# A change to a kernel

A Trainium2 kernel in Tile. Each change is traced through the code before it is run; then its result is given, and at the end why.

## The inputs

From the reference program:

~~~python
D_MODEL = 1024
BATCH = 1
SEQ = 256
DEPTH = 1
CTX_LEN = 256
GRID_W = 64
F_GROUPS = 4
F_GROUP_DIM = 128
F_DIM = F_GROUPS * F_GROUP_DIM
NQK_HEADS = 4
NV_HEADS = 8
DK = 128
DV = 128
QK_DIM = NQK_HEADS * DK
V_DIM = NV_HEADS * DV
QKV_DIM = 2 * QK_DIM + V_DIM
CONV_K = 3
CHUNK = 64
BETA_OFF = QKV_DIM
A_OFF = BETA_OFF + 2 * NV_HEADS
GDN_IN_COLS = A_OFF + 2 * NV_HEADS
Z_OFF = GDN_IN_COLS
F_OFF = Z_OFF + V_DIM
GA_OFF = F_OFF + F_DIM
GB_OFF = GA_OFF + D_MODEL
IN_COLS = GB_OFF + D_MODEL
N_EXPERTS = 32
TOP_K = 4
D_EXPERT = D_MODEL
SWIGLU_ALPHA = 1.702
SWIGLU_LIMIT = 7.0
MOE_BLOCK = 128
EPS = 1e-6
kernel_name = 'hybrid_fnet_gdn_moe_dit_block'
_drawn_inputs = setup_inputs
def setup_inputs(seed: int = 0) -> dict:
    key = jax.random.key(seed)
    ks = jax.random.split(key, 32)
    D = D_MODEL
    nrm = lambda k, shape, s: jax.random.normal(k, shape, jnp.float32) * s
    dt = jnp.exp(jax.random.uniform(ks[11], (DEPTH, 2, NV_HEADS), jnp.float32, math.log(1e-3), math.log(1e-1)))
    return {
        'x': nrm(ks[0], (BATCH, SEQ, D), 1.0),
        'c': nrm(ks[1], (BATCH, D), 1.0),
        'ctx': nrm(ks[2], (BATCH, CTX_LEN, D), 1.0),
        'c_ctx': nrm(ks[3], (D,), 1.0),
        'w_mod': nrm(ks[4], (DEPTH, D, 6 * D), 0.5 * D ** -0.5),
        'b_mod': nrm(ks[5], (DEPTH, 6 * D), 0.02),
        'norm1_g': 1.0 + nrm(ks[6], (DEPTH, D), 0.05),
        'norm2_g': 1.0 + nrm(ks[7], (DEPTH, D), 0.05),
        'w_in': nrm(ks[8], (DEPTH, D, IN_COLS), D ** -0.5),
        'conv_w': nrm(ks[9], (DEPTH, CONV_K, CONV_K, QKV_DIM), 1.0 / CONV_K),
        'a_log': jnp.log(jax.random.uniform(ks[10], (DEPTH, 2, NV_HEADS), jnp.float32, 1.0, 16.0)),
        'dt_bias': dt + jnp.log(-jnp.expm1(-dt)),
        'gdn_norm_g': 1.0 + nrm(ks[12], (DEPTH, DV), 0.05),
        'w_fourier_out': nrm(ks[13], (DEPTH, F_DIM, D), F_DIM ** -0.5),
        'w_gdn_out': nrm(ks[14], (DEPTH, V_DIM, D), V_DIM ** -0.5),
        'w_merge_out': nrm(ks[15], (DEPTH, D, D), D ** -0.5),
        'w_router': nrm(ks[16], (DEPTH, D, N_EXPERTS), D ** -0.5),
        'b_router': nrm(ks[17], (DEPTH, N_EXPERTS), 0.01),
        'w_gate': nrm(ks[18], (DEPTH, N_EXPERTS, D, D_EXPERT), D ** -0.5),
        'b_gate': nrm(ks[19], (DEPTH, N_EXPERTS, D_EXPERT), 0.01),
        'w_up': nrm(ks[20], (DEPTH, N_EXPERTS, D, D_EXPERT), D ** -0.5),
        'b_up': nrm(ks[21], (DEPTH, N_EXPERTS, D_EXPERT), 0.01),
        'w_down': nrm(ks[22], (DEPTH, N_EXPERTS, D_EXPERT, D), D_EXPERT ** -0.5),
        'b_down': nrm(ks[23], (DEPTH, N_EXPERTS, D), 0.01),
        'final_norm_g': 1.0 + nrm(ks[24], (D,), 0.05),
    }
def setup_inputs(seed=0):
    import zlib
    import numpy as np
    out = dict(_drawn_inputs(seed))
    spreads = {}
    factors = {'ctx': 4.506,
     'c_ctx': 5.917,
     'norm1_g': 3.125,
     'gdn_norm_g': 6.589,
     'b_router': 40.194,
     'b_gate': 64.0,
     'b_up': 64.0,
     'b_down': 64.0,
     'norm2_g': 6.104}
    for name, (base, spread) in spreads.items():
        noise = np.random.default_rng([zlib.crc32(name.encode()), seed]).standard_normal(out[name].shape)
        drawn = base * np.exp(spread * noise) if base else spread * noise
        out[name] = __import__('jax').numpy.asarray(drawn.astype(out[name].dtype))
    for name, factor in factors.items():
        out[name] = (out[name] * factor).astype(out[name].dtype)
    return out
~~~

## The kernel

This version passes the check below. Parts that the changes do not touch are left out, as marked.

~~~python
from contextlib import ExitStack
from itertools import chain
import numpy as np
import concourse.bass as bass
import concourse.tile as tile
from concourse import mybir
from concourse._compat import with_exitstack
F32 = mybir.dt.float32
F32R = mybir.dt.float32r
U32 = mybir.dt.uint32
I32 = mybir.dt.int32
AF = mybir.ActivationFunctionType
ALU = mybir.AluOpType
AX = mybir.AxisListType
PSUM = bass.MemoryType.PSUM
D = 1024
EPS = 1e-6
DK = 128
NE = 32
CAP = 64
NOV = 15
NPG = 13
NPG2 = 4
NEAR = 4
FT = ((0, 0, 1, 1, 0, 0, 0, 1, 0, 0, 0, 0, 0, 0, 1, 0), 13)
MODB = (0, 2, 0, 1, 1, 3, 1, 0, 2, 2, 2, 2)
EP = 1
FP = 1
AG = ((2, 2), (2, 1))
ZV = (0, 0, 1, 0, 0, 0, 0, 0)
NKR = 2
BP = (1, 2)
EN1 = 'GG'
EN2 = 'VV'
NZ = 1
FS = (1, 1, 1, 1, 1, 1, 2, 3, 1, 3, 3, 3, 3, 2, 0, 2)
KOFF, QOFF, VOFF, BOFF, ZOFF, FOFF, GAOFF, GBOFF = 512, 0, 1024, 2048, 2080, 3104, 3616, 4640
_C = {}
_o = 0
for _n, _w in (("ident", 128), ("before", 128), ("ones", 1), ("iota", 64), ("pid", 1),
               ("mle", 128), ("mge", 128), ("mgt", 128), ("mlt", 128), ("par0", 1), ("par1", 1), ("cgt", 64), ("clt", 64), ("ceq", 64),
               ("cle", 64), ("cge", 64), ("ev", 1), ("od", 1), ("sel", 32), ("cc", 128), ("sc", 128), ("cl", 1024)):
    _C[_n] = (_o, _w)
    _o += _w
NCST = _o
NKEPT, NEARLY = _C["mle"][0], _C["cl"][0]
def _constants():
    a = np.zeros((128, NCST), np.float32)
    def put(n, v):
        o, w = _C[n]
        a[:, o:o + w] = v
    t = np.arange(128)[:, None]
    i = np.arange(128)[None, :]
    same = (t // 64) == (i // 64)
    put("ident", t == i)
    put("mle", same & (t <= i))
    put("mge", same & (t >= i))
    put("mgt", same & (t > i))
    put("mlt", same & (t < i))
    put("par0", t < 64)
    put("par1", t >= 64)
    j = np.arange(64)[None, :]
    tl = t % 64
    put("cgt", tl > j)
    put("clt", tl < j)
    put("cle", tl <= j)
    put("ceq", tl == j)
    put("cge", tl >= j)
    put("ev", (t // 32) % 2 == 0)
    put("od", (t // 32) % 2 == 1)
    put("sel", (t % 32) == np.arange(32)[None, :])
    put("before", t < i)
    put("ones", 1.0)
    put("iota", np.broadcast_to(j, (128, 64)))
    put("pid", t % 32)
    pos = np.arange(256)
    ang = 2.0 * np.pi * ((pos[:, None] * pos[None, :]) % 256) / 256.0
    cs = np.concatenate([np.cos(ang), np.sin(ang)], axis=1) / 16.0
    put("cl", cs.reshape(2, 128, 512).transpose(1, 0, 2).reshape(128, 1024))
    ang = 2.0 * np.pi * ((t * i) % 128) / 128.0
    put("cc", np.cos(ang) / np.sqrt(128.0))
    put("sc", -np.sin(ang) / np.sqrt(128.0))
    return a
@with_exitstack
def hybrid_block(es: ExitStack, tc: tile.TileContext, cst, x, c, ctx, c_ctx, w_mod, b_mod, norm1_g, norm2_g, w_in,
                 conv_w, a_log, dt_bias, gdn_norm_g, w_fourier_out, w_gdn_out, w_merge_out, w_router, b_router,
                 w_gate, b_gate, w_up, b_up, w_down, b_down, final_norm_g, out):
    nc = tc.nc
    V, A, G, PE, SP = nc.vector, nc.scalar, nc.gpsimd, nc.tensor, nc.sync
    mm = PE.matmul
    cp = es.enter_context(tc.tile_pool(name="cp", bufs=1))
    pg = es.enter_context(tc.tile_pool(name="pg", bufs=NPG))
    t1 = es.enter_context(ExitStack())
    tmp = t1.enter_context(tc.tile_pool(name="tmp", bufs=2))
    ring = es.enter_context(ExitStack())
    rg = ring.enter_context(tc.tile_pool(name="rg", bufs=3, side="right"))
    ps = t1.enter_context(tc.tile_pool(name="ps", bufs=1, space=PSUM))
    _nb = {"pj": 2, "pf": 2, "sc": 4}
    _tb = {"a": 3, "b": 2, "bv": 2, "rr": 2, "ye": 2, "ff": 3, "mr": 1}
    def P(tag):
        return ps.tile([128, 512], F32, name="ps_" + tag, tag=tag, bufs=_nb[tag])
    def T(tag):
        return tmp.tile([128, 512], F32, name=tag, tag=tag, bufs=_tb[tag])
    def sm(name, *shape):
        return cp.tile([128, *shape], F32, name=name)
    def smt(name, *shape):
        return tmp.tile([128, *shape], F32, name=name, bufs=1)
    def page(name, dtype=F32, tag="pg"):
        return pg.tile([128, 2048], dtype, name=name, tag=tag, bufs=NPG if tag == "pg" else 2)
    def load(src, name, tag="pg"):
        t_ = page(name, tag=tag)
        n = src.shape[1]
        SP.dma_start(out=t_.rearrange("p (a b) -> p a b", a=n), in_=src)
        return t_.rearrange("p (a b) -> p a b", a=n)
    def kview(w):
        return w.rearrange("(k p) n -> p k n", p=128)
    def bc3(ap, a, b):
        return ap.rearrange("p (o n) -> p o n", o=1).broadcast_to([128, a, b])
    last_raw = [None]
    def raw_tile(src):
        r = rg.tile([128, 1024], F32, name="raw", tag="raw", bufs=3)
        last_raw[0] = SP.dma_start(out=r.rearrange("p (k n) -> p k n", k=src.shape[1]), in_=src).ins
        return r
    def wsplit(src, eng, r=None):
        k = src.shape[1]
        r = r or raw_tile(src)
        hi = rg.tile([128, 1024], F32R, name="hi", tag="hi", bufs=3)
        lo = rg.tile([128, 1024], F32R, name="lo", tag="lo", bufs=3)
        A.copy(hi, r)
        eng.tensor_tensor(out=lo, in0=r, in1=hi.bitcast(F32), op=ALU.subtract)
        return [v.rearrange("p (k n) -> p k n", k=k) for v in (hi, lo)]
    def mm3(out_, pairs, start=True, stop=True):
        n = len(pairs)
        for i, ((sh_, sl_), (mh_, ml_)) in enumerate(pairs):
            mm(out_, sh_, mh_, start=start and i == 0, stop=False)
            mm(out_, sh_, ml_, start=False, stop=False)
            mm(out_, sl_, mh_, start=False, stop=stop and i == n - 1)
    x0_pg = load(x[0].rearrange("(t p) d -> p t d", p=128), "x0_pg")
    ctx_pg = load(ctx[0].rearrange("(t p) d -> p t d", p=128), "ctx_pg")
    cs, cs1 = sm("cs", NKEPT), smt("cs1", NEARLY - NKEPT)
    rows = T("b")
    rows_a, rows_b, rows_c = rows[:, 0:128], rows[0:16, 128:256], rows[0:40, 256:384]
    cw_rows = conv_w[0].rearrange("a b (j p) -> (a b j) p", p=128)
    A.dma_start(out=rows_c[0:8, :], in_=c[0].rearrange("(k p) -> k p", p=128))
    A.dma_start(out=rows_c[8:16, :], in_=c_ctx.rearrange("(k p) -> k p", p=128))
    A.dma_start(out=cs, in_=cst[:, 0:NKEPT])
    A.dma_start(out=rows_c[16:24, :], in_=norm1_g[0].rearrange("(k p) -> k p", p=128))
    A.dma_start(out=rows_c[24:40, :], in_=b_mod[0, 0:2048].rearrange("(k p) -> k p", p=128))
    G.dma_start(out=rows_a, in_=cw_rows[0:128])
    G.dma_start(out=rows_b, in_=cw_rows[128:144])
    def C(n):
        o, w = _C[n]
        return cs[:, o:o + w] if o < NKEPT else cs1[:, o - NKEPT:o - NKEPT + w]
    ident = C("ident")
    par32 = (C("ev"), C("od"))
    alog_b, dtb_b, gng_b = smt("alog_b", 16), smt("dtb_b", 16), smt("gng_b", 128)
    G.dma_start(out=alog_b, in_=a_log.rearrange("l d h -> l (d h)").broadcast_to([128, 16]))
    G.dma_start(out=dtb_b, in_=dt_bias.rearrange("l d h -> l (d h)").broadcast_to([128, 16]))
    G.dma_start(out=gng_b, in_=gdn_norm_g.broadcast_to([128, 128]))
    wba = T("ff")[:, 0:256].rearrange("p (k n) -> p k n", k=8)
    wr = smt("wr", 8, 32)
    brb = smt("brb", 32)
    G.dma_start(out=brb, in_=b_router.broadcast_to([128, 32]))
    def wcols(off, n, ks=8, k0=0):
        return kview(w_in[0])[:, k0:k0 + ks, off:off + n]
    wm, kraw = [], []
    for hc in range(2):
        wm.append([page("wm").rearrange("p (k w n) -> p k w n", k=2, w=2) for k in range(4)])
        for k in range(8):
            SP.dma_start(out=wm[hc][k // 2][:, k % 2],
                         in_=w_mod[0, k * 128:(k + 1) * 128, 0:2048].rearrange("p (w n) -> p w n", w=2)[:, :, 512 * hc:512 * hc + 512])
        if hc == 0:
            SP.dma_start(out=wba, in_=kview(w_in[0])[:, :, BOFF:BOFF + 32])
            kraw = [raw_tile(wcols(KOFF + 128 * h, 128)) for h in range(NKR)]
    SP.dma_start(out=cs1, in_=cst[:, NKEPT:NEARLY])
    SP.dma_start(out=wr, in_=kview(w_router[0]))
    colv, cvw = smt("colv", 40), smt("cvw", 144)
    p = P("sc")
    PE.transpose(p[:, 0:40], rows_c, ident[:40, :40])
    V.tensor_copy(colv, p[:, 0:40])
    p = P("sc")
    PE.transpose(p[:, 0:128], rows_a, ident)
    PE.transpose(p[:, 128:144], rows_b, ident[:16, :16])
    V.tensor_copy(cvw, p[:, 0:144])
    def cw(tap, j):
        o = tap * 16 + j
        return cvw[:, o:o + 1]
    scT = smt("scT", 8, 32)
    V.memset(scT, 0.0)
    A.activation(scT[:, :, 0:2], colv[:, 0:16].rearrange("p (s k) -> p k s", s=2), AF.Silu)
    sh1, a1 = smt("sh1", 8, 2), smt("a1", 8, 2)
    def mod_a(hc):
        pm = P("sc")
        for k in range(8):
            for j in range(4):
                mm(pm[32 * j:32 * j + 32, 0:256], scT[:, k, :], wm[hc][k // 2][:, k % 2, j // 2, 256 * (j % 2):256 * (j % 2) + 256],
                   start=(k == 0), stop=(k == 7))
        mrow = T("a")
        A.copy(mrow[:, 0:256], pm[:, 0:256])
        pt = P("sc")
        for q in range(2):
            PE.transpose(pt[:, q * 128:(q + 1) * 128], mrow[:, q * 128:(q + 1) * 128], ident)
        ptv = pt[:, 0:256].rearrange("p (q w jj m) -> p w jj q m", q=2, w=2, jj=2)
        ks = slice(4 * hc, 4 * hc + 4)
        for w, dst in ((0, sh1), (1, a1)):
            V.tensor_tensor(out=dst[:, ks].rearrange("p (jj q) s -> p jj q s", jj=2), in0=ptv[:, w, :, :, 0:2],
                            in1=colv[:, 24 + 8 * w + 4 * hc:28 + 8 * w + 4 * hc].rearrange("p (jj q s) -> p jj q s", jj=2, s=1).broadcast_to([128, 2, 2, 2]),
                            op=ALU.add)
        V.scalar_tensor_tensor(out=a1[:, ks], in0=a1[:, ks], scalar=1.0,
                               in1=colv[:, 16 + 4 * hc:20 + 4 * hc].rearrange("p (k s) -> p k s", s=1).broadcast_to([128, 4, 2]),
                               op0=ALU.add, op1=ALU.mult)
    mh = sm("mh", 16)
    V.memset(mh, -0.5)
    ss, rstd = smt("ss", 4), smt("rstd", 4)
    seqs = (ctx_pg, x0_pg)
    junk = page("junk").rearrange("p (t d) -> p t d", t=2)
    for s in range(2):
        for t in range(2):
            A.activation(junk[:, t, :], seqs[s][:, t, :], AF.Square, accum_out=ss[:, 2 * s + t:2 * s + t + 1])
    V.tensor_scalar(ss, ss, 1.0 / D, EPS, op0=ALU.mult, op1=ALU.add)
    G.tensor_tensor(out=rstd, in0=ss, in1=mh[:, 0:4], op=ALU.pow)
    for s in range(2):
        for t in range(2):
            V.tensor_scalar_mul(seqs[s][:, t, :], seqs[s][:, t, :], rstd[:, 2 * s + t:2 * s + t + 1])
    us = [[page(f"u{s}{q}", F32R).rearrange("p (k t) -> p k t", k=8) for q in range(2)] for s in range(2)]
    def u(s, k, c0=0, c1=256):
        return [us[s][q][:, k, c0:c1] for q in range(2)]
    mrow2 = []
    dram = es.enter_context(tc.tile_pool(name="dram", bufs=1, space=bass.MemoryType.DRAM))
    mdram = dram.tile([2, 4, 512], F32, name="mdram")
    def fill_mod():
        for b in range(2):
# ... lines 233 to 250 left out
            mrow2.append(mr)
            SP.dma_start(out=mdram[b], in_=mr[0:128:32, :])
    def take(gen, n=1):
        for _ in range(n):
            next(gen, 0)
    fm = fill_mod()
    pb = P("pf")
    for k in range(8):
# ... lines 259 to 261 left out
        for s in range(2):
# ... lines 263 to 265 left out
            m = 1 - s
            o = slice(256 * s, 256 * s + 256)
            if s == 0:
                A.activation(uf[:, o], p[:, 0:256], AF.Identity, bias=sh1[:, k, m:m + 1], scale=a1[:, k, m:m + 1])
                A.copy(us[s][0][:, k, :], uf[:, o])
            else:
# ... lines 272 to 285 left out
    beta = smt("beta", 4, 16)
    A.activation(beta, ba[:, :, 0:16], AF.Exp, scale=-1.0)
    V.tensor_scalar_add(beta, beta, 1.0)
    V.reciprocal(beta, beta)
    zz = smt("zz", 4, 16)
    V.tensor_tensor(out=zz, in0=ba[:, :, 16:32], in1=dtb_b.rearrange("p (o n) -> p o n", o=1).broadcast_to([128, 4, 16]), op=ALU.add)
    e1 = smt("e1", 4, 16)
    A.activation(e1, zz, AF.Abs)
    A.activation(e1, e1, AF.Exp, scale=-1.0)
    w1 = smt("w1", 4, 16)
    V.tensor_scalar_add(w1, e1, 1.0)
    lnw = smt("lnw", 4, 16)
    A.activation(lnw, w1, AF.Ln)
    V.scalar_tensor_tensor(out=e1, in0=w1, scalar=-1.0, in1=e1, op0=ALU.add, op1=ALU.subtract)
# ... lines 300 to 302 left out
    V.scalar_tensor_tensor(out=zz, in0=zz, scalar=0.0, in1=lnw, op0=ALU.max, op1=ALU.add)
# ... lines 304 to 306 left out
    V.scalar_tensor_tensor(out=lg, in0=zz, scalar=-1.0, in1=nea.rearrange("p (o n) -> p o n", o=1).broadcast_to([128, 4, 16]),
                           op0=ALU.mult, op1=ALU.mult)
# ... lines 309 to 319 left out
    def decay(t, d, lhs, col, dst, eng):
        r = T("rr")
        eng.tensor_tensor(out=r.rearrange("p (h n) -> p h n", h=8),
                          in0=lg[:, t, 8 * d:8 * d + 8].rearrange("p (h o) -> p h o", o=1).broadcast_to([128, 8, 64]),
                          in1=bc3(C(col), 8, 64), op=ALU.mult)
        e = P("sc")
        mm(e, C(lhs), r, start=True, stop=True)
        A.activation(dst, e, AF.Exp)
    ah = [page("ah0").rearrange("p (m n) -> p m n", n=64), page("ah1").rearrange("p (m n) -> p m n", n=64)]
    def conv(raw, has_ctx, j, dst):
        w_ = 512 if has_ctx else 256
        o = 256 if has_ctx else 0
        acc = T("a")
        A.activation(acc[:, :w_], raw[:, :w_], AF.Copy, scale=cw(4, j))
        def tap(ov, iv, wap):
            V.scalar_tensor_tensor(out=ov, in0=iv, scalar=wap, in1=ov, op0=ALU.mult, op1=ALU.add)
# ... lines 336 to 348 left out
    def proj(out_, w, s):
        mm3(out_, [((w[0][:, k, :], w[1][:, k, :]), u(s, k)) for k in range(8)])
# ... lines 351 to 353 left out
    def decay_a():
        for d in range(2):
            r = rE[d]
            for t in range(4):
                E1[d].tensor_tensor(out=r[:, t], in0=lg[:, t, 8 * d:8 * d + 8].rearrange("p (h o) -> p h o", o=1).broadcast_to([128, 8, 64]),
                                        in1=bc3(C(("cgt", "clt")[d]), 8, 64), op=ALU.mult)
            for t in range(4):
                e = P("sc")
                mm(e, C(("mle", "mge")[d]), r[:, t].rearrange("p h n -> p (h n)"), start=True, stop=True)
                A.activation(ah[d][:, 8 * t:8 * t + 8, :].rearrange("p m n -> p (m n)"), e, AF.Exp)
    def beta_a(d):
        for t in range(4):
            av, r = ah[d][:, 8 * t:8 * t + 8, :], rE[d][:, t]
            E2[d].tensor_tensor(out=r, in0=beta[:, t, 8 * d:8 * d + 8].rearrange("p (h o) -> p h o", o=1).broadcast_to([128, 8, 64]),
                                in1=bc3(C(("cgt", "clt")[d]), 8, 64), op=ALU.mult)
            E2[d].tensor_tensor(out=av, in0=av, in1=r, op=ALU.mult)
# ... lines 370 to 376 left out
    for h in range(4):
        w = wsplit(wcols(KOFF + 128 * h, 128), V, kraw[h] if h < NKR else None)
        p = P("pj")
        for s in range(2):
# ... lines 381 to 393 left out
    for t2 in range(2):
        pv = pkk[t2].rearrange("p (m n) -> p m n", n=64)
        kd = T("bv").rearrange("p (m n) -> p m n", n=64)
        q = slice(8 * t2, 8 * t2 + 8)
        V.tensor_tensor(out=kd, in0=pv, in1=bc3(C("ceq"), 8, 64), op=ALU.mult)
        V.tensor_reduce(out=ssk[:, q], in_=kd, axis=AX.X, op=ALU.add)
        V.tensor_scalar_add(ssk[:, q], ssk[:, q], EPS)
        V.reciprocal(nk2[:, q], ssk[:, q])
        V.tensor_tensor(out=kd, in0=pv, in1=nk2[:, q].rearrange("p (m o) -> p m o", o=1).broadcast_to([128, 8, 64]), op=ALU.mult)
# ... lines 403 to 408 left out
    def byh(v):
        return v.rearrange("p (t h o) -> p t h o", t=4, o=1).broadcast_to([128, 4, 4, 2])
# ... lines 411 to 417 left out
    def fill_zf():
        for g in range(4):
# ... lines 420 to 425 left out
            for hh in range(2):
                r = slice(64 * hh, 64 * hh + 64)
                for t in range(2):
                    A.activation(zg[r, t ^ hh, 256 * g:256 * g + 256], p[r, 256 * t:256 * t + 256], AF.Silu)
# ... lines 430 to 460 left out
    def factors():
# ... lines 462 to 465 left out
        nk = smt("nk", 16)
        G.tensor_tensor(out=nk, in0=ssk, in1=mh, op=ALU.pow)
        for d in range(2):
            V.tensor_tensor(out=bn[:, d].rearrange("p t (h o) -> p t h o", o=2),
                            in0=beta[:, :, 8 * d:8 * d + 8].rearrange("p t (h o) -> p t h o", o=2), in1=byh(nk), op=ALU.mult)
        V.scalar_tensor_tensor(out=cf, in0=bn2, scalar=-1.0, in1=egc, op0=ALU.mult, op1=ALU.mult)
# ... lines 472 to 479 left out
    for h in range(8):
        if h == FP:
            factors()
        take(fz, ZV[h])
        w = wsplit(wcols(VOFF + 128 * h, 128), G)
        p = P("pj")
# ... lines 486 to 495 left out
    def fill_q():
# ... lines 497 to 511 left out
        for hh in range(2):
            r = slice(64 * hh, 64 * hh + 64)
            for t in range(2):
                V.tensor_scalar(epsn[r, t ^ hh, :], p[r, 4 * t:4 * t + 4], EPS, DK * EPS, op0=ALU.add, op1=ALU.mult)
        yield
        p = P("sc")
# ... lines 518 to 534 left out
        def gate(b, j, eng):
            w = wsplit(wcols((GAOFF, GBOFF)[b] + 128 * j, 128), eng)
            p = P("pf")
            proj(p[:, 0:256], w, 1)
            A.activation(gab[b][:, j, :], p[:, 0:256], AF.Sigmoid)
# ... lines 540 to 560 left out
        V.scalar_tensor_tensor(out=xc[:, d], in0=ah[d][:, :, o:o + 32], scalar=par32[d], in1=ah[d][:, :, 32 - o:64 - o],
                               op0=ALU.mult, op1=ALU.add)
        V.transpose(xt[:, d].rearrange("p j i -> p (j i)") if d == 0 else xt[:, d].rearrange("p i j -> p j i"),
                    xc[:, d].rearrange("p m j -> p j m"))
    for s in range(31):
        n = 31 - s
        pv = prod[:, 0:2 * n * (s + 1)].rearrange("p (d i c) -> p d i c", d=2, i=n)
        V.tensor_tensor(out=pv, in0=tt[:, :, s, 0:s + 1].rearrange("p d (o c) -> p d o c", o=1).broadcast_to([128, 2, n, s + 1]),
                        in1=xt[:, :, s, s + 1:32].rearrange("p d (i o) -> p d i o", o=1).broadcast_to([128, 2, n, s + 1]), op=ALU.mult)
        tv = tt[:, :, s + 1:32, 0:s + 1]
        V.tensor_tensor(out=tv, in0=tv, in1=pv, op=ALU.subtract)
    take(fz, NZ)
    qz = page("qz")
    qT = qz[:, 0:1024].rearrange("p (h t) -> p h t", h=4)
    dft = qz[:, 1024:2048]
    SP.dma_start(out=dft, in_=cst[:, NEARLY:NEARLY + 1024])
    zT = page("zT", F32R).rearrange("p (q g t) -> p q g t", q=2, g=4)
    tb, yt = xc, prod[:, 0:1024].rearrange("p (m n) -> p m n", n=32)
# ... lines 579 to 585 left out
    for s in range(2):
        for d in range(2):
            for b in range(2):
                A.activation(ub[s][:, d, :, 32 * b:32 * b + 32], uc[:, d, 16 * s:16 * s + 16, :], AF.Copy, scale=par32[b])
    for s in range(2):
        p = P("sc")
        pv = p.rearrange("p (m n) -> p m n", n=32)
        for ml in range(16):
            m = 16 * s + ml
            for d in range(2):
                for hh in range(2):
                    k0 = 64 * hh + 32 * (1 - d)
                    o0 = 64 * hh + 32 * d
                    mm(pv[o0:o0 + 32, ml, :], ah[d][k0:k0 + 32, m, 32 * d:32 * d + 32], uc[k0:k0 + 32, d, m, :], start=True, stop=True)
        A.activation(yt[:, 16 * s:16 * s + 16, :], pv, AF.Copy, scale=-1.0)
        p = P("sc")
        pv = p.rearrange("p (m n) -> p m n", n=32)
        for ml in range(16):
            m = 16 * s + ml
            for q in range(4):
                r = slice(32 * q, 32 * q + 32)
                mm(pv[r, ml, :], tb[r, q % 2, m, :], yt[r, m, :], start=True, stop=True)
        for d in range(2):
# ... lines 609 to 612 left out
    S = o_st = None
    fill = chain(fill_q(), fz, fill_gates())
    for s in range(2):
# ... lines 616 to 618 left out
        for n in range(4):
            st = 4 * s + n
            ch = (n, 3 - n)
            ti = [2 * s + ch[d] // 2 for d in range(2)]
            hf = [ch[d] % 2 for d in range(2)]
            R = [slice(64 * hf[d], 64 * hf[d] + 64) for d in range(2)]
            sl = (0, 1, 1, 0)[n]
            first, last = st == 0, st == 7
            Sn = None if last else page("S").rearrange("p (d n) -> p d n", d=2)
            for g in range(2):
                gs = slice(512 * g, 512 * g + 512)
                bv = T("bv")
                for d in range(2):
                    G.tensor_tensor(out=bv[R[d]].rearrange("p (h n) -> p h n", h=4), in0=vtok[s][R[d], ch[d] // 2, gs].rearrange("p (h n) -> p h n", h=4),
                                    in1=mix[R[d], 0, st, 4 * g:4 * g + 4].rearrange("p (h o) -> p h o", o=1).broadcast_to([64, 4, 128]), op=ALU.mult)
                if first:
                    rr = bv
                else:
# ... lines 637 to 643 left out
                    for hl in range(4):
                        V.scalar_tensor_tensor(out=rr[:, hl * 128:hl * 128 + 128], in0=p[:, hl * 128:hl * 128 + 128],
                                               scalar=mix[:, 1, st, 4 * g + hl:4 * g + hl + 1], in1=bv[:, hl * 128:hl * 128 + 128],
                                               op0=ALU.mult, op1=ALU.add)
                p = P("sc")
# ... lines 649 to 652 left out
                if not last:
                    ye = T("ye")
                    V.tensor_tensor(out=ye.rearrange("p (h n) -> p h n", h=4), in0=p.rearrange("p (h n) -> p h n", h=4),
                                    in1=mix[:, 2, st, 4 * g:4 * g + 4].rearrange("p (h o) -> p h o", o=1).broadcast_to([128, 4, 128]), op=ALU.mult)
                if s == 1:
                    ysb = T("a")
# ... lines 659 to 674 left out
                if s == 1:
# ... lines 676 to 691 left out
                    for hl in range(4):
                        h = 4 * g + hl
                        V.scalar_tensor_tensor(out=o_st[:, sl, h * 128:h * 128 + 128], in0=p[:, hl * 128:hl * 128 + 128],
                                               scalar=mix[:, 3, st, h:h + 1], in1=isb[:, hl * 128:hl * 128 + 128], op0=ALU.mult, op1=ALU.add)
                take(fill, FS[2 * st + g])
            S = Sn
    for _ in fill:
# ... lines 699 to 704 left out
    def fetch(n=1):
        for _ in range(n):
            m, i = divmod(nload[0], 4)
            w, e = order[m]
            r = nload[0] - NEAR
            nload[0] += 1
            t_ = page("we") if r < 0 or r % (NPG + NPG2) >= NPG2 else pg2[0].tile([128, 2048], F32, name="we2", tag="pg2")
            t_ = t_.rearrange("p (a b) -> p a b", a=2)
            SP.dma_start(out=t_, in_=w[0, e, 256 * i:256 * i + 256, :].rearrange("(p r) n -> p r n", r=2))
            ahead.append(t_)
    def wload():
        if len(ahead) < 4:
            fetch(4 - len(ahead))
        r = ahead[:4]
        del ahead[:4]
        return r
    ms = smt("ms", 2, 8)
    ybT = [page("ybTh", F32R).rearrange("p (k c n) -> p k c n", k=8, c=4), page("ybTl", F32R).rearrange("p (k c n) -> p k c n", k=8, c=4)]
    for sl in (1, 0):
        for h in range(8):
            junk = T("a")
            A.activation(junk[:, 0:128], o_st[:, sl, h * 128:(h + 1) * 128], AF.Square, accum_out=ms[:, sl, h:h + 1])
        msv = ms[:, sl, :].rearrange("p (h o) -> p h o", o=2)
        V.scalar_tensor_tensor(out=msv, in0=msv, scalar=1.0 / DK, in1=epsn[:, sl, :].rearrange("p (h o) -> p h o", o=1).broadcast_to([128, 4, 2]),
                               op0=ALU.mult, op1=ALU.add)
        G.tensor_tensor(out=ms[:, sl, :], in0=ms[:, sl, :], in1=mh[:, 0:8], op=ALU.pow)
        for h in range(8):
            V.scalar_tensor_tensor(out=o_st[:, sl, h * 128:(h + 1) * 128], in0=o_st[:, sl, h * 128:(h + 1) * 128], scalar=ms[:, sl, h:h + 1],
# ... lines 733 to 752 left out
        V.tensor_tensor(out=mg[:, 0:256], in0=p[:, 0:256], in1=gab[1][:, j, :], op=ALU.mult)
        V.tensor_tensor(out=mg[:, 0:256], in0=mg[:, 0:256], in1=gab[0][:, j, :], op=ALU.add)
        A.copy(mT[0][:, j, :], mg[:, 0:256])
        V.tensor_tensor(out=mT[1][:, j, :], in0=mg[:, 0:256], in1=mT[0][:, j, :].bitcast(F32), op=ALU.subtract)
    def spread(b, j, dst, q):
        q.dma_start(out=dst, in_=mdram[b, j:j + 1, :].broadcast_to([128, 512]))
        return dst
    g1b, sh2b, a2b = [[spread(b, 2 * q + j, T(tag), SP) for j in range(2)] for b, q, tag in ((0, 0, "ff"), (0, 1, "ye"), (1, 0, "bv"))]
    x_pg = load(x[0].rearrange("(t p) d -> p t d", p=128), "x_pg", "pk")
    h2 = page("h2", tag="pk").rearrange("p (t d) -> p t d", t=2)
    p = P("sc")
# ... lines 764 to 770 left out
    V.tensor_tensor(out=brb, in0=brb, in1=p[:, 0:32], op=ALU.add)
    p_l = P("pf")
    ss2 = smt("ss2", 2, 4)
    def logits(g):
        p = P("sc")
        for t in range(2):
            for kl in range(2):
                PE.transpose(p[:, (2 * t + kl) * 128:(2 * t + kl + 1) * 128], h2[:, t, (2 * g + kl) * 128:(2 * g + kl + 1) * 128], ident)
        hT = T("rr")
        A.copy(hT, p)
        for t in range(2):
            for kl in range(2):
                mm(p_l[:, t * 32:t * 32 + 32], hT[:, (2 * t + kl) * 128:(2 * t + kl + 1) * 128], wr[:, 2 * g + kl, :],
                   start=(g == 0 and t == 0 and kl == 0), stop=(g == 3 and t == 1 and kl == 1))
    for g in range(4):
# ... lines 786 to 797 left out
        pv, gv = p.rearrange("p (t n) -> p t n", t=2), mg.rearrange("p (t n) -> p t n", t=2)
        gsl = slice(256 * g, 256 * g + 256)
        V.tensor_tensor(out=gv, in0=pv, in1=bc3(g1b[g // 2][:, 256 * (g % 2):256 * (g % 2) + 256], 2, 256), op=ALU.mult)
        V.tensor_tensor(out=x_pg[:, :, gsl], in0=x_pg[:, :, gsl], in1=gv, op=ALU.add)
        for t in range(2):
            A.activation(gv[:, t, :], x_pg[:, t, gsl], AF.Square, scale=1.0 / 32.0, accum_out=ss2[:, t, g:g + 1])
        V.tensor_tensor(out=h2[:, :, gsl], in0=x_pg[:, :, gsl], in1=bc3(a2b[g // 2][:, 256 * (g % 2):256 * (g % 2) + 256], 2, 256), op=ALU.mult)
    logits(3)
    ring.close()
    pg2.append(es.enter_context(tc.tile_pool(name="pg2", bufs=NPG2, side="right", reuse_waits="tile")))
# ... lines 808 to 810 left out
    V.tensor_reduce(out=rs2, in_=ss2, axis=AX.X, op=ALU.add)
    V.tensor_scalar_add(rs2, rs2, EPS)
    G.tensor_tensor(out=rs2, in0=rs2, in1=mh[:, 0:2], op=ALU.pow)
    lo, m8, ixf = smt("lo", 2, 32), smt("m8", 2, 8), smt("ixf", 2, 8)
    ix = tmp.tile([128, 2, 8], U32, name="ix", bufs=1)
# ... lines 816 to 818 left out
        V.scalar_tensor_tensor(out=lo[:, t, :], in0=p_l[:, 32 * t:32 * t + 32], scalar=rs2[:, t:t + 1], in1=brb, op0=ALU.mult, op1=ALU.add)
# ... lines 820 to 823 left out
    V.tensor_tensor(out=hot, in0=iota[:, 0:32].rearrange("p (a b e) -> p a b e", a=1, b=1).broadcast_to([128, 2, 4, 32]),
                    in1=ixf[:, :, 0:4].rearrange("p t (q o) -> p t q o", o=1).broadcast_to([128, 2, 4, 32]), op=ALU.is_equal)
    V.tensor_reduce(out=msk, in_=hot.rearrange("p t q e -> p t e q"), axis=AX.X, op=ALU.add)
# ... lines 827 to 830 left out
    p = P("sc")
    mm(p[:, 0:32], C("before"), msk[:, 0, :], start=True, stop=True)
    mm(p[:, 32:64], C("before"), msk[:, 1, :], start=True, stop=False)
    mm(p[:, 32:64], C("ones").broadcast_to([128, 128]), msk[:, 0, :], start=False, stop=True)
    posm = sm("posm", 2, 32)
    V.scalar_tensor_tensor(out=posm, in0=p[:, 0:64].rearrange("p (t n) -> p t n", t=2), scalar=1.0, in1=msk, op0=ALU.add, op1=ALU.mult)
    V.tensor_scalar_add(posm, posm, -1.0)
    V.tensor_tensor(out=et, in0=m8[:, :, 0:4], in1=m8[:, :, 0:1].broadcast_to([128, 2, 4]), op=ALU.subtract)
    A.activation(et, et, AF.Exp)
    V.tensor_reduce(out=sw, in_=et, axis=AX.X, op=ALU.add)
    V.reciprocal(sw, sw)
    V.tensor_tensor(out=et, in0=et, in1=sw.rearrange("p (t o) -> p t o", o=1).broadcast_to([128, 2, 4]), op=ALU.mult)
    V.tensor_tensor(out=hot, in0=hot, in1=et.rearrange("p t (q o) -> p t q o", o=1).broadcast_to([128, 2, 4, 32]), op=ALU.mult)
    V.tensor_reduce(out=wt, in_=hot.rearrange("p t q e -> p t e q"), axis=AX.X, op=ALU.add)
    t1.close()
    tmp2 = es.enter_context(tc.tile_pool(name="tmp2", bufs=2, reuse_waits="tile"))
    def T(tag, bufs=2, n=512):
        return tmp2.tile([128, n], F32, name=tag, tag=tag, bufs=bufs)
    ps2 = es.enter_context(tc.tile_pool(name="ps2", bufs=1, space=PSUM, reuse_waits="tile"))
    _nb2 = {"gu": 3, "dn": 1, "tp": 2, "st": 2}
    def Q(tag):
        return ps2.tile([128, 512], F32, name="ps_" + tag, tag=tag, bufs=_nb2[tag])
    biasr = tmp2.tile([128, 1024], F32R, name="biasr", bufs=1)
    bdn = T("ov", 1, 1024)
    pick = cp.tile([128, 64], F32R, name="pick")
    half = sm("half", 2)
    def bias_parts():
        braw = T("xg", 2, 1024)
        for b, src in enumerate((b_gate, b_up)):
            for g in range(2):
                for part in range(2):
                    r = slice(64 * g + 32 * part, 64 * g + 32 * part + 32)
                    A.dma_start(out=braw[r, 512 * b:512 * b + 512], in_=src[0, :, 512 * g:512 * g + 512])
        A.dma_start(out=bdn[64:96, :], in_=b_down[0])
        G.tensor_copy(biasr, braw)
        for g in range(2):
            r = slice(64 * g + 32, 64 * g + 64)
            G.tensor_tensor(out=biasr[r], in0=braw[r], in1=biasr[r].bitcast(F32), op=ALU.subtract)
        iv = ident.rearrange("p (g l e) -> p g l e", g=2, l=2)
        V.tensor_tensor(out=pick.rearrange("p (g e) -> p g e", g=2), in0=iv[:, :, 0, :], in1=iv[:, :, 1, :], op=ALU.add)
        V.tensor_reduce(out=half, in_=pick.bitcast(F32).rearrange("p (g e) -> p g e", g=2), axis=AX.X, op=ALU.add)
    ov = {}
    ov_ei = cp.tile([128, NOV], I32, name="ov_ei")
    ov_h, ov_p, ov_w = sm("ov_h", NOV), sm("ov_p", NOV, 2), sm("ov_w", NOV, 2)
    def first_part():
        wpad = T("oh", 2)
        V.memset(wpad, 0.0)
        wpv = wpad.rearrange("p (t n) -> p t n", n=128)
        for t in range(2):
            V.tensor_copy(wpv[:, t, 64:96], wt[:, t, :])
        p = Q("tp")
        for t in range(2):
            PE.transpose(p[:, t * 128:(t + 1) * 128], wpv[:, t, :], ident)
        wT0 = T("ow", 2)
        A.copy(wT0[:, 0:256], p[:, 0:256])
        for t in range(2):
            for g in range(2):
                p = Q("st")
                mm(p, wT0[64:96, t * 128:(t + 1) * 128], bdn[64:96, 512 * g:512 * g + 512], start=True, stop=True)
                gsl = slice(512 * g, 512 * g + 512)
                bd = T("ys", 2)
                V.tensor_tensor(out=bd, in0=p, in1=g2b[g], op=ALU.mult)
                V.tensor_tensor(out=x_pg[:, t, gsl], in0=x_pg[:, t, gsl], in1=bd, op=ALU.add)
            yield
        p = Q("tp")
        mm(p[0:32, 0:128], msk[:, 0, :], C("ones").broadcast_to([128, 128]), start=True, stop=False)
        mm(p[0:32, 0:128], msk[:, 1, :], C("ones").broadcast_to([128, 128]), start=False, stop=True)
        nvT = T("oh", 2)[0:32, 0:128]
        V.tensor_single_scalar(nvT, p[0:32, 0:128], CAP + 0.5, ALU.is_gt)
        for b in range(2, 256 // CAP):
            V.scalar_tensor_tensor(out=nvT, in0=p[0:32, 0:128], scalar=CAP * b + 0.5, in1=nvT, op0=ALU.is_gt, op1=ALU.add)
        p = Q("tp")
        mm(p[:, 0:32], nvT, C("before")[0:32, 0:32], start=True, stop=True)
        mm(p[:, 32:64], nvT, ident[0:32, 0:32], start=True, stop=True)
        mm(p[:, 64:65], nvT, C("ones")[0:32], start=True, stop=True)
        nv = sm("nv", 65)
        V.tensor_copy(nv, p[:, 0:65])
        nov_i = cp.tile([128, 1], I32, name="nov_i")
        V.tensor_copy(nov_i, nv[:, 64:65])
        ov["n"] = nc.values_load(nov_i[0:1, 0:1], min_val=0, max_val=NOV)
        yield
        lists = T("ov", 1, 1024)
        sel = lists[:, 0:NOV * 32].rearrange("p (i e) -> p i e", e=32)
        sb_ = lists[:, 512:512 + NOV * 32].rearrange("p (i e) -> p i e", e=32)
        it_b = iota[:, 0:NOV].rearrange("p (i o) -> p i o", o=1).broadcast_to([128, NOV, 32])
        V.tensor_tensor(out=sb_, in0=it_b, in1=bc3(nv[:, 0:32], NOV, 32), op=ALU.subtract)
        V.tensor_tensor(out=sel, in0=sb_, in1=bc3(nv[:, 32:64], NOV, 32), op=ALU.is_lt)
        V.scalar_tensor_tensor(out=sel, in0=sb_, scalar=0.0, in1=sel, op0=ALU.is_ge, op1=ALU.mult)
        yield
        ov_b, ov_e = sm("ov_b", NOV), sm("ov_e", NOV)
        V.scalar_tensor_tensor(out=sb_, in0=sb_, scalar=1.0, in1=sel, op0=ALU.add, op1=ALU.mult)
        V.tensor_reduce(out=ov_b, in_=sb_, axis=AX.X, op=ALU.add)
        yield
        V.tensor_tensor(out=sb_, in0=sel, in1=bc3(iota[:, 0:32], NOV, 32), op=ALU.mult)
        V.tensor_reduce(out=ov_e, in_=sb_, axis=AX.X, op=ALU.add)
        V.tensor_copy(ov_ei, ov_e)
        V.tensor_scalar(ov_h, ov_e, C("pid"), None, op0=ALU.is_equal)
        for t in range(2):
            yield
            V.tensor_tensor(out=sb_, in0=sel, in1=bc3(posm[:, t, :], NOV, 32), op=ALU.mult)
            V.tensor_reduce(out=ov_p[:, :, t], in_=sb_, axis=AX.X, op=ALU.add)
            V.scalar_tensor_tensor(out=ov_p[:, :, t], in0=ov_b, scalar=-float(CAP), in1=ov_p[:, :, t], op0=ALU.mult, op1=ALU.add)
            yield
            V.tensor_tensor(out=sb_, in0=sel, in1=bc3(wt[:, t, :], NOV, 32), op=ALU.mult)
            V.tensor_reduce(out=ov_w[:, :, t], in_=sb_, axis=AX.X, op=ALU.add)
    def rows2(k):
        o = 256 * (k // 2) + k % 2
        return slice(o, o + 255, 2)
    last_ow, last_xg = [None], [None]
    def prep(pos, wgt, ne):
        n = 64 * ne
        oh = T("oh", 2)
        ohv = oh[:, 0:2 * n].rearrange("p (t e n) -> p t e n", t=2, e=ne)
        V.tensor_tensor(out=ohv, in0=iota.rearrange("p (a b n) -> p a b n", a=1, b=1).broadcast_to([128, 2, ne, 64]),
                        in1=pos.rearrange("p t (e o) -> p t e o", o=1).broadcast_to([128, 2, ne, 64]), op=ALU.is_equal)
        ow = T("ow", 2)
        owv = ow[:, 0:4 * n].rearrange("p (t e b n) -> p t e b n", t=2, e=ne, b=2)
        for b in range(2):
            last_ow[0] = G.tensor_tensor(out=owv[:, :, :, b, :], in0=ohv,
                                         in1=wgt.rearrange("p t (e o) -> p t e o", o=1).broadcast_to([128, 2, ne, 64]), op=ALU.mult).ins
        xg = T("xg", 2, 512 * ne).rearrange("p (k n) -> p k n", k=8)
        for kq in range(2):
            p = Q("tp")
            for kl in range(4):
                k = 4 * kq + kl
                for t in range(2):
                    mm(p[:, kl * n:(kl + 1) * n], h2[:, t, rows2(k)], oh[:, n * t:n * t + n], start=(t == 0), stop=(t == 1))
            last_xg[0] = A.copy(xg[:, 4 * kq:4 * kq + 4, :], p[:, 0:4 * n].rearrange("p (k n) -> p k n", k=4)).ins
        def weights():
            wT = T("wT", 2, 256 * ne).rearrange("p (e n) -> p e n", e=ne)
            p = Q("tp")
            for e in range(ne):
                for t in range(2):
                    PE.transpose(p[:, (2 * e + t) * 128:(2 * e + t + 1) * 128], ow[:, 2 * n * t + 128 * e:2 * n * t + 128 * e + 128], ident)
            A.copy(wT, p[:, 0:256 * ne].rearrange("p (e n) -> p e n", e=ne))
            return wT
        return xg, weights
    def rowsel(v):
        t_ = tmp2.tile([128, 128], F32R, name="rowsel", bufs=2)
        G.tensor_copy(t_.rearrange("p (g n) -> p g n", g=2), v.broadcast_to([128, 2, 64]))
        return t_
    def gate_up(wgu, xg, oneh):
        pp = []
        for b in range(2):
            p = Q("gu")
            for k in range(8):
                w = wgu[b][k // 2][:, k % 2, :]
                for g in range(2):
                    mm(p[64 * g:64 * g + 64, :], xg[:, k, :], w[:, 512 * g:512 * g + 512], start=(k == 0), stop=False)
            mm(p, oneh, biasr[:, 512 * b:512 * b + 512], start=False, stop=True)
            pp.append(p)
        gt = T("gt", 1)
        V.tensor_scalar_min(gt, pp[0], 7.0)
        sg = T("sg", 1)
        A.activation(sg, gt, AF.Sigmoid, scale=1.702)
        up = T("up", 1)
        V.tensor_scalar(up, pp[1], 7.0, -7.0, op0=ALU.min, op1=ALU.max)
        V.scalar_tensor_tensor(out=up, in0=up, scalar=1.0, in1=gt, op0=ALU.add, op1=ALU.mult)
        G.tensor_tensor(out=up, in0=up, in1=sg, op=ALU.mult)
        p = Q("tp")
        for q in range(4):
            PE.transpose(p[:, q * 128:(q + 1) * 128], up[:, rows2(q)], ident)
        aT = T("aT", 2).rearrange("p (q n) -> p q n", q=4)
        A.copy(aT, p.rearrange("p (q n) -> p q n", q=4))
        return aT
    def down(wd, aT, wT):
        p = Q("dn")
        for f in range(8):
            w = wd[f // 2][:, f % 2, :]
            for g in range(2):
                mm(p[64 * g:64 * g + 64, :], aT[:, f % 4, 64 * (f // 4):64 * (f // 4) + 64], w[:, 512 * g:512 * g + 512],
                   start=(f == 0), stop=(f == 7))
        ys = T("ys", 2)
        V.tensor_tensor(out=ys, in0=p, in1=g2r, op=ALU.mult)
        for t in range(2):
            for g in range(2):
                p = Q("st")
                mm(p, wT[64 * g:64 * g + 64, t * 128:(t + 1) * 128], ys[64 * g:64 * g + 64, :], start=True, stop=True)
                gsl = slice(512 * g, 512 * g + 512)
                V.tensor_tensor(out=x_pg[:, t, gsl], in0=x_pg[:, t, gsl], in1=p, op=ALU.add)
    def further_blocks():
        with tc.For_i(0, ov["n"]) as i:
            e = nc.values_load(ov_ei[0:1, bass.ds(i, 1)], engines=[mybir.EngineType.SP], min_val=0, max_val=NE - 1)
            cur_ = T("cur", 1, 5)
            V.tensor_copy(cur_[:, 0:2], ov_p[:, bass.ds(i, 1), :].rearrange("p o t -> p (o t)"))
            V.tensor_copy(cur_[:, 2:4], ov_w[:, bass.ds(i, 1), :].rearrange("p o t -> p (o t)"))
            V.tensor_copy(cur_[:, 4:5], ov_h[:, bass.ds(i, 1)])
            def wfetch(w):
                ts = []
                for i in range(4):
                    t_ = page("ovw").rearrange("p (k n) -> p k n", k=2)
                    SP.dma_start(out=t_, in_=w[0, bass.ds(e, 1), 256 * i:256 * i + 256, :].rearrange("o (p r) n -> p (o r) n", r=2))
                    ts.append(t_)
                return ts
            xg, weights = prep(cur_[:, 0:2].rearrange("p (t e) -> p t e", e=1), cur_[:, 2:4].rearrange("p (t e) -> p t e", e=1), 1)
            row = tmp2.tile([128, 2], F32, name="row", bufs=1)
            V.tensor_tensor(out=row, in0=cur_[:, 4:5].broadcast_to([128, 2]), in1=half, op=ALU.mult)
            oneh = rowsel(row.rearrange("p (g o) -> p g o", o=1))
            wgu = [wfetch(w_gate), wfetch(w_up)]
            aT = gate_up(wgu, xg, oneh)
            down(wfetch(w_down), aT, weights()[:, 0, :])
    def pair(j):
        return prep(posm[:, :, 2 * j:2 * j + 2], wt[:, :, 2 * j:2 * j + 2], 2)
    cur, pend = pair(0), None
    with tc.issue_after(last_xg[0]):
        bias_parts()
    with tc.issue_after(last_xg[0]):
        g2b = [spread(1, 2 + g, tmp2.tile([128, 512], F32, name="g2b", bufs=2), A) for g in range(2)]
    with tc.issue_after(last_ow[0]):
        g2r = tmp2.tile([128, 512], F32, name="g2r", bufs=1)
        for g in range(2):
            G.tensor_copy(g2r[64 * g:64 * g + 64], g2b[g][64 * g:64 * g + 64])
    fp = first_part()
    for e in range(NE):
        el = e % 2
        wgu = [wload(), wload()]
        oneh = rowsel(pick.bitcast(F32).rearrange("p (g e) -> p g e", g=2)[:, :, e:e + 1])
        aT = gate_up(wgu, cur[0][:, :, 64 * el:64 * el + 64], oneh)
        if el == 0:
            wT = cur[1]()
        if pend:
            down(wload(), *pend)
        if el == 1 and e + 1 < NE:
            cur = pair((e + 1) // 2)
        if e >= 2:
            take(fp)
        pend = (aT, wT[:, el, :])
    for _ in fp:
        pass
    w = wload()
    fng = page("fng")[:, 0:1024]
    A.dma_start(out=fng, in_=final_norm_g.rearrange("(o n) -> o n", o=1).broadcast_to([128, 1024]))
    down(w, *pend)
    further_blocks()
    ssf, rsf = sm("ssf", 2, 2), sm("rsf", 2)
    for t in range(2):
        for g in range(2):
            junk = T("ys", 2)
            A.activation(junk, x_pg[:, t, 512 * g:512 * g + 512], AF.Square, scale=1.0 / 32.0, accum_out=ssf[:, t, g:g + 1])
        V.tensor_scalar(rsf[:, t:t + 1], ssf[:, t, 0:1], ssf[:, t, 1:2], EPS, op0=ALU.add, op1=ALU.add)
        G.tensor_tensor(out=rsf[:, t:t + 1], in0=rsf[:, t:t + 1], in1=mh[:, 0:1], op=ALU.pow)
        for g in range(2):
            gsl = slice(512 * g, 512 * g + 512)
            V.scalar_tensor_tensor(out=x_pg[:, t, gsl], in0=x_pg[:, t, gsl], scalar=rsf[:, t:t + 1], in1=fng[:, gsl], op0=ALU.mult, op1=ALU.mult)
            (SP, A)[g].dma_start(out=out[0, t * 128:(t + 1) * 128, gsl], in_=x_pg[:, t, gsl])
_INS = ['x', 'c', 'ctx', 'c_ctx', 'w_mod', 'b_mod', 'norm1_g', 'norm2_g', 'w_in', 'conv_w', 'a_log', 'dt_bias', 'gdn_norm_g',
        'w_fourier_out', 'w_gdn_out', 'w_merge_out', 'w_router', 'b_router', 'w_gate', 'b_gate', 'w_up', 'b_up', 'w_down', 'b_down',
        'final_norm_g']
_OUTS = [((1, 256, 1024), 'float32')]
def kernel(**inputs):
    import numpy as _np
    import concourse.bacc as _bacc
    import concourse.tile as _tile
    from concourse import mybir as _mybir
    from concourse.bass_utils import run_bass_kernel_spmd as _run
    nc = _bacc.Bacc("TRN2", target_bir_lowering=False, num_devices=1)
    arrays, args = {}, []
    for name in ['cst'] + _INS:
        a = _np.ascontiguousarray(_constants() if name == 'cst' else inputs[name])
        arrays[f"in_{name}_dram"] = a
        args.append(nc.dram_tensor(f"in_{name}_dram", a.shape, _mybir.dt.from_np(a.dtype), kind="ExternalInput").ap())
    for i, (shape, dtype) in enumerate(_OUTS):
        dt = _mybir.dt.from_np(_np.dtype(dtype))
        args.append(nc.dram_tensor(f"out_{i}_dram", shape, dt, kind="ExternalOutput").ap())
    with _tile.TileContext(nc, schedule_with_timeline_sim=True) as tc:
        hybrid_block(tc, *args)
    r = _run(nc, [arrays], core_ids=[0])
    got = tuple(r.results[0][f"out_{i}_dram"] for i in range(len(_OUTS)))
    return got[0]
~~~

## The check

Each version is built for the chip and then run in the instruction-level simulator with its race detector on. The run must end, and the outputs must be finite and agree with the reference within bounds. A version can fail by a data race, a semaphore race, a deadlock, NaN or inf, wrong values, a read of memory that it has not written, or a refusal by the build. The simulator fills memory that was never written with NaN and refuses most reads of bytes that still belong to an earlier tile. Tile gives a tile its slot at its first write; tiles of one tag take their slots in the order in which the code first writes them, while other ready work may be reordered; a deadlock over slots is found when the kernel is built. The race detector takes semaphore waits and drains, with what follows from them, as order. Queue order serves between TensorE's matmuls and transposes, except in the row-tile case below; on another engine it does not order a compute instruction's write after an earlier compute instruction's read, whatever the distance. It also counts as data races, when nothing orders them, two engines on one PSUM bank and 32-partition quadrant, reads included; two matmuls from different row tiles of one tiling mode into one bank and quadrant; and two Pool instructions in which different Q7 cores both read or both write the same 16 partitions, the cores being counted from each operand's start partition. A wait on an engine's compute instruction covers its earlier compute instructions. Most reads of SBUF or PSUM bytes last written under another tensor's name are refused, padding included.

## Change 1, to the kernel above

~~~diff
--- before.py
+++ after.py
@@ -993,7 +993,7 @@
         aT = T("aT", 2).rearrange("p (q n) -> p q n", q=4)
         A.copy(aT, p.rearrange("p (q n) -> p q n", q=4))
         return aT
-    def down(wd, aT, wT):
+    def down(wd, aT, wT, tags=("st", "st", "st", "st"), after=None):
         p = Q("dn")
         for f in range(8):
             w = wd[f // 2][:, f % 2, :]
@@ -1004,10 +1004,12 @@
         V.tensor_tensor(out=ys, in0=p, in1=g2r, op=ALU.mult)
         for t in range(2):
             for g in range(2):
-                p = Q("st")
+                p = Q(tags[2 * t + g])
                 mm(p, wT[64 * g:64 * g + 64, t * 128:(t + 1) * 128], ys[64 * g:64 * g + 64, :], start=True, stop=True)
                 gsl = slice(512 * g, 512 * g + 512)
                 V.tensor_tensor(out=x_pg[:, t, gsl], in0=x_pg[:, t, gsl], in1=p, op=ALU.add)
+                if after:
+                    after(t, g)
     def further_blocks():
         with tc.For_i(0, ov["n"]) as i:
             e = nc.values_load(ov_ei[0:1, bass.ds(i, 1)], engines=[mybir.EngineType.SP], min_val=0, max_val=NE - 1)
@@ -1060,19 +1062,23 @@
     w = wload()
     fng = page("fng")[:, 0:1024]
     A.dma_start(out=fng, in_=final_norm_g.rearrange("(o n) -> o n", o=1).broadcast_to([128, 1024]))
-    down(w, *pend)
     further_blocks()
     ssf, rsf = sm("ssf", 2, 2), sm("rsf", 2)
-    for t in range(2):
-        for g in range(2):
-            junk = T("ys", 2)
-            A.activation(junk, x_pg[:, t, 512 * g:512 * g + 512], AF.Square, scale=1.0 / 32.0, accum_out=ssf[:, t, g:g + 1])
-        V.tensor_scalar(rsf[:, t:t + 1], ssf[:, t, 0:1], ssf[:, t, 1:2], EPS, op0=ALU.add, op1=ALU.add)
-        G.tensor_tensor(out=rsf[:, t:t + 1], in0=rsf[:, t:t + 1], in1=mh[:, 0:1], op=ALU.pow)
-        for g in range(2):
-            gsl = slice(512 * g, 512 * g + 512)
-            V.scalar_tensor_tensor(out=x_pg[:, t, gsl], in0=x_pg[:, t, gsl], scalar=rsf[:, t:t + 1], in1=fng[:, gsl], op0=ALU.mult, op1=ALU.mult)
-            (SP, A)[g].dma_start(out=out[0, t * 128:(t + 1) * 128, gsl], in_=x_pg[:, t, gsl])
+    ysc = [T("ow", 2) for t in range(2)]
+    def after(t, g):
+        if g == 0:
+            V.tensor_tensor(out=ysc[t], in0=x_pg[:, t, 0:512], in1=fng[:, 0:512], op=ALU.mult)
+        junk = T("oh", 2)
+        A.activation(junk, x_pg[:, t, 512 * g:512 * g + 512], AF.Square, scale=1.0 / 32.0, accum_out=ssf[:, t, g:g + 1])
+        if g == 1:
+            V.tensor_scalar(rsf[:, t:t + 1], ssf[:, t, 0:1], ssf[:, t, 1:2], EPS, op0=ALU.add, op1=ALU.add)
+            G.tensor_tensor(out=rsf[:, t:t + 1], in0=rsf[:, t:t + 1], in1=mh[:, 0:1], op=ALU.pow)
+            A.activation(ysc[t], ysc[t], AF.Copy, scale=rsf[:, t:t + 1])
+            A.dma_start(out=out[0, t * 128:(t + 1) * 128, 0:512], in_=ysc[t])
+            V.scalar_tensor_tensor(out=x_pg[:, t, 512:1024], in0=x_pg[:, t, 512:1024], scalar=rsf[:, t:t + 1], in1=fng[:, 512:1024],
+                                   op0=ALU.mult, op1=ALU.mult)
+            SP.dma_start(out=out[0, t * 128:(t + 1) * 128, 512:1024], in_=x_pg[:, t, 512:1024])
+    down(w, *pend, tags=("st", "st", "gu", "gu"), after=after)
 _INS = ['x', 'c', 'ctx', 'c_ctx', 'w_mod', 'b_mod', 'norm1_g', 'norm2_g', 'w_in', 'conv_w', 'a_log', 'dt_bias', 'gdn_norm_g',
         'w_fourier_out', 'w_gdn_out', 'w_merge_out', 'w_router', 'b_router', 'w_gate', 'b_gate', 'w_up', 'b_up', 'w_down', 'b_down',
         'final_norm_g']
~~~

### Trace

1. The hunks in order.
   - `down` gains `tags` (default all "st") and `after=None`.
   - Its last loop takes `Q(tags[2 * t + g])` and calls `after(t, g)` behind each add into `x_pg`.
   - The call `down(w, *pend)` leaves its place before `further_blocks()`, so `w`, `aT` and `wT` now live across the dynamic loop (tags pg, pg2, aT, wT).
   - The final norm becomes the function `after`. It uses two `ysc` tiles of tag "ow", junk in tag "oh" (formerly "ys"), and `ssf`, `rsf`, `fng`, `x_pg`, `out`.
   - The final `down` runs after the loop with tags st, st, gu, gu.

2. Default callers first. The main loop's `down(wload(), *pend)` and the loop body's `down(wfetch(w_down), aT, weights()[:, 0, :])` use "st" four times and `after=None`. They emit the old instructions. The parameter hides the outer name `after` inside `down`, so the loop body does not call the new function. Closed.

3. Can holding `w` starve the page pool inside the loop? There are 32*3*4 = 384 page loads in `fetch`, and `w` is the last four, 380 to 383. With `r = nload[0] - NEAR`, r is 376, 377, 378, 379. Modulo `NPG + NPG2` = 17 (17*22 = 374) this gives 2, 3, 4, 5. The test `>= NPG2` sends the first two to "pg2" and the last two to "pg". `fng` takes another "pg" slot, so 13 - 3 = 10 remain for "ovw".

4. The body asks for 4 gate pages, 4 up pages and, after `gate_up`, 4 down pages, 12 in all. Gate and up take 8 of the 10 and the first two down pages take the rest. Down page 3 waits for a gate page to be released. The gate matmuls that release it need `xg` and gate page DMAs, all earlier in code than the waiting DMA. `mm(p[64 * g:64 * g + 64, :], xg[:, k, :], w[...], start=(k == 0), stop=False)` needs no down page. So the third down DMA waits on PE, and PE waits only on work earlier in the code. There is no cycle. Formerly 12 fitted beside `fng` exactly; now SP stalls briefly, but it can proceed.

5. A second iteration: every ovw page's last reader is in the body, so the same 10 slots are free again. Neither `w` nor `fng` needs a release inside the body. Zero iterations also leave their contents untouched. The "pg2" half of `w` has no competitor, since the loop uses only `page`.

6. The other tiles held across the loop: `pend[0]` is the `aT` of e = 31, in one of 2 slots. The body's `T("aT", 2)` takes the other; the e = 30 tile there was last read by `down` at e = 31, before the loop. Each iteration has one aT, dead after its `down`. `wT` of pair 15 holds one of 2 "wT" slots. The other held pair 14, last read by `down` at e = 30 with pend of e = 29. The body's `weights()` takes that slot once per iteration. Can the body need two of either at once? No: `gate_up` and `weights` each run once, and the loop's back edge is a full barrier.

7. Are bytes of `w`, `aT`, `wT` ready when read after the loop? Their writes (SP DMA, `A.copy`) stand before the loop and PE reads them after it. Tile makes the waits, as it must for `fng`, written on A's DMA queue before the loop and read by V after. No bytes change owner, because the slots are released only after the final `down`.

8. Does the new order alter sums? `x_pg` is read, added to and written for each block, and addition of the last expert's block merely moves behind the overflow blocks. Float rounding alone differs. `h2`, `posm` and `ov_*` do not depend on it.

9. PSUM in the final `down`. "dn" has one bank, used again after the loop's reader `V.tensor_tensor(out=ys, in0=p, ...)`. The four products use st, st, gu, gu. Each is [128, 512] fp32, 2048 bytes, one bank. "gu" has 3 slots and the body takes 2; both are read by V before release. `wT[64 * g:64 * g + 64, ...]` makes g = 0 and g = 1 different row tiles. Could both land in one bank unordered? The two t = 0 tiles are both in "st" with two slots, and the t = 1 tiles are in separate "gu" slots. Any reuse of a bank follows the V read of its previous holder. Two live tiles never share a bank, so no pair collides.

10. `ysc`: `T("ow", 2)` with n = 512 gives [128, 512], the tag's size already. Slots come at the first write, `V.tensor_tensor(out=ysc[t], in0=x_pg[:, t, 0:512], in1=fng[:, 0:512], op=ALU.mult)`: t = 0 then t = 1. Both slots are free, as the loop's "ow" was read by PE transposes in `weights()`. There are no later "ow" tiles to wait behind them. `junk` in "oh" is written four times over two slots; nothing reads it, and Tile releases each after its activation.

11. Are the values complete at each call? `after(0, 0)` runs behind the add into columns 0:512 of t = 0, the only add of this `down` there, since half g of `ys` carries output columns 512g on. The Square of scale 1/32 puts sum/1024 into `ssf[:, t, g:g + 1]`. At g = 1 both entries are written, so `rsf` = ssf0 + ssf1 + EPS and then pow by `mh` = -0.5 on G. This is the same formula as before.

12. Then `A.activation(ysc[t], ysc[t], AF.Copy, scale=rsf[:, t:t + 1])` multiplies x*g by the root: (x*g)*r in place of (x*r)*g. A per-partition scale with `AF.Copy` is a form that `conv` uses, and the Trainium skill's ScalarE page gives scale as a `[128,1]` pointer operand. In place at identical addresses is elementwise. Cross-engine edges V to A, G to A and G to V are tracked accesses of tiles, so each gets a wait.

13. Hazards on `x_pg`: A's Square reads columns 512:1024 and V then overwrites them with `V.scalar_tensor_tensor(out=x_pg[:, t, 512:1024], ...)`. V also needs `rsf`, which comes from that Square's accumulator; Tile orders the write after the read too. Columns 0:512 are not overwritten after `after(t, 0)`. The junk write does not alias them. All V operands start at partition 0 in SBUF, one quadrant. G's pow sees [128, 1] at start partition 0 on both inputs and output, so each Q7 core stays on its 16 partitions.

14. Output: A writes columns 0:512 from `ysc[t]`, SP writes 512:1024 from `x_pg`, for t = 0 and 1. That is all of [256, 1024], with no overlap. Each DMA follows its tile's last write by a tracked dependency, and no later write touches either source.

15. Removed waits: the old final loop used "ys" for junk; the final `down` still allocates one "ys". `ssf` and `rsf` are created in `cp` at the same place as before. `ov["n"]` is loaded in `first_part`, drained by `for _ in fp` before the loop, so the loop's inputs do not depend on the moved call.

16. Weighing: no fault found. The riskiest new access is the dynamic loop's page allocation with two "pg" slots held by `w` and one by `fng`; it closes because the third down page waits only on gate matmuls that precede it. Forecast: the outputs agree and the run ends. The remaining doubt lies in how the builder treats tiles kept across the loop.

Verdict before the run: it passes the check (chance of passing: 88 in 100).

### Result

The version deadlocked.

~~~text
DeadlockException: Deadlock detected!
Tile ovw_8847 (needed by I-8791, BassTileLoopBlock from kernel.py::1014) is waiting for a slot of tag 'pg' of pool 'pg' (bufs=13); only 3 of that tag's slots are held (by fng_8789, we_8785, we_8787), but this control-flow block can't start until as many are free as its body uses.
If the tiles on a line above must be live at the same time, raise bufs= for their tag or give some of them another tag.
  line 1101, in kernel: with _tile.TileContext(nc, schedule_with_timeline_sim=True) as tc:
~~~

## Trying a fix

The message refuses the start of the loop block: 3 of the 13 "pg" slots are held, by `fng_8789`, `we_8785` and `we_8787`. The body's three `wfetch` calls allocate 12 pages, and the block needs all its slots free before it starts, so the gradual release of step 4 cannot help. Before the change only `fng` was held and 12 fitted. Moving `down(w, *pend)` behind `further_blocks()` keeps `w` live: step 3's r of 376 to 379 gives 2 to 5 modulo 17, so two of its pages are "pg", and 10 remain. Their only reader comes after the loop, hence the deadlock. A repair must keep all of `w` out of "pg". "pg2" has four slots, which the body leaves alone; sending group 95 there keeps the early loads and the moved call.

~~~diff
--- before.py
+++ after.py
@@ -709,5 +709,5 @@
             r = nload[0] - NEAR
             nload[0] += 1
-            t_ = page("we") if r < 0 or r % (NPG + NPG2) >= NPG2 else pg2[0].tile([128, 2048], F32, name="we2", tag="pg2")
+            t_ = page("we") if r < 0 or (m < 3 * NE - 1 and r % (NPG + NPG2) >= NPG2) else pg2[0].tile([128, 2048], F32, name="we2", tag="pg2")
             t_ = t_.rearrange("p (a b) -> p a b", a=2)
             SP.dma_start(out=t_, in_=w[0, e, 256 * i:256 * i + 256, :].rearrange("(p r) n -> p r n", r=2))
~~~

With all four pages of `w` in "pg2", only `fng` holds a "pg" slot and the body's 12 fit the 13 again. The new waits are on r of 374 and 375 and on the earlier "pg2" pages; all are read by matmuls coded before `w` is loaded, so no cycle arises. Pool sizes stay. "aT" and "wT" each hold one of two slots across the loop, and the body uses one. A second refusal there is the main doubt. Chance of passing: 88 in 100.

The patched version passed the check.

The run confirms the cause and the forecast: the loop block starts, and no second refusal follows for "aT" or "wT". The patch cures the fault for the check, and the final `down` stays behind the loop; the patched version was not run on a chip. It gives up two "pg" places: the last two pages of `w` now wait for readers of r = 374 and 375. Of the waits that the try names, only these two are new; the first two pages of `w` waited on earlier "pg2" pages before the patch too. The try's "must" is too strong, since more "pg" slots would also serve if the space allows. Raising `NPG` alone needs a recount, because it is also part of the modulus: at `NPG = 15`, r of 376 to 379 gives 15 to 18 modulo 19, all four pages of `w` go to "pg", and with `fng` only 10 of the 15 slots remain.

## Why change 1 failed

The deciding rule comes from the message: a control-flow block starts only when as many slots of a tag are free as its body uses, so a slot held for a reader behind the block is lost to the body throughout. Before the change, `down(w, *pend)` stood in front of `further_blocks()` and released the pages of `w` in time.

On a chip. The build stops while the instructions are being ordered, so no program exists and nothing reaches a chip.

The trace in hindsight. Step 4 went wrong. It had the right numbers, 10 free slots against 12 asked for, and then wrote "now SP stalls briefly, but it can proceed". It assumed that the block may start with fewer free slots than its body uses and take the rest as the body's own pages are released, as in straight-line code.

The printed code gave a sign: 12 body pages plus `fng` fill `NPG = 13` exactly, and the kernel before the change calls `down(w, *pend)` before the loop. Step 4 noted that exact fit and drew nothing from it.

Step 5, "Neither `w` nor `fng` needs a release inside the body", rests on the same error: two of the three held "pg" slots must be free before the block can start. Step 16 repeats it by closing the page allocation on the argument of step 4. Step 3's count of held slots is right. Step 6 finds one free slot for `aT` and `wT` each, and the patched version, which still holds both across the loop, bears it out.

To carry over. When a change moves the last reader of pool tiles behind a dynamic loop, add the slots of that tag held across the loop to those that the body uses, and compare with `bufs`. A body can reuse slots, as the loop here does with its four "st" tiles on two slots. But where its tiles of a tag number no more than `bufs`, do not count on reuse to fit them into the slots left over: here the 12 pages were not fitted into the 10 free.
